# Transformer forward pass with feed-forward, pooling, differential, retention and cross mixers

A Trainium2 kernel in Tile, and a series of changes to it. Each change is traced through the code, then its result is given.

The kernel runs five gated feed-forward layers and four mixers over 256 tokens of width 1024, with the residual held as two 128-row tiles in `self.X`. `load` walks `stream_order`: a DMA on `nc.sync` fills one of three `raw` tiles, and ScalarE and VectorE split it into a float32r half `wh` and a remainder `wl`, so that a product is the sum of three partial products. Activations are split the same way into `act` tiles. Short results use the four PSUM banks of `pmm`; scores and long accumulations use the four of `pacc`. `defer` and `tick` place closures in the emitted code by an estimated TensorE clock, `until` pops them early when their data is needed, and Tile adds semaphores and slot waits.

## The inputs

The reference program's inputs, by name, type and shape:

~~~text
x: float32 [1, 256, 1024]
mem: float32 [1, 256, 1024]
norm_g: float32 [2, 3, 1024]
ffn_w_up: float32 [2, 2, 1024, 5632]
ffn_w_down: float32 [2, 2, 2816, 1024]
mem_norm_g: float32 [1024]
mem_w_kv: float32 [2, 1024, 1024]
pool_w_in: float32 [1, 1024, 1536]
pool_w_group: float32 [1, 4, 256, 256]
pool_scale: float32 [1, 1024]
pool_w_out: float32 [1, 1536, 1024]
diff_w_in: float32 [1, 1024, 3584]
diff_lambda: float32 [1, 4, 64]
diff_norm_g: float32 [1, 128]
diff_w_out: float32 [1, 1536, 1024]
mlstm_w_in: float32 [0, 1024, 4616]
mlstm_conv_w: float32 [0, 4, 2048]
mlstm_gate_b: float32 [0, 2, 4]
mlstm_norm_g: float32 [0, 1024]
mlstm_w_out: float32 [0, 1536, 1024]
gla_w_in: float32 [0, 1024, 3600]
gla_gate_w2: float32 [0, 16, 512]
gla_gate_b: float32 [0, 512]
gla_norm_g: float32 [0, 1024]
gla_w_out: float32 [0, 1536, 1024]
final_norm_g: float32 [1024]
mem_2: float32 [1, 256, 1024]
g_pre_mix_2: float32 [1, 1024]
w_in_2: float32 [1, 1024, 3072]
w_out_2: float32 [1, 1024, 1024]
g_post_mix_2: float32 [1, 1024]
g_pre_cross_2: float32 [1, 1024]
g_mem_2: float32 [1, 1024]
w_cq_2: float32 [1, 1024, 1024]
w_ckv_2: float32 [1, 1024, 2048]
w_co_2: float32 [1, 1024, 1024]
g_post_cross_2: float32 [1, 1024]
g_pre_ffn_2: float32 [1, 1024]
w_gate_up_2: float32 [1, 1024, 5632]
w_down_2: float32 [1, 2816, 1024]
g_post_ffn_2: float32 [1, 1024]
~~~

## The kernel

This version passes the check below.

~~~python
import heapq
import math
from contextlib import ExitStack
import numpy as np
import concourse.bass as bass
import concourse.bacc as _bacc
import concourse.tile as _tile
from concourse import mybir
from concourse.bass_utils import run_bass_kernel_spmd as _run
F32 = mybir.dt.float32
FR = mybir.dt.float32r
AF = mybir.ActivationFunctionType
OP = mybir.AluOpType
AX = mybir.AxisListType
P = 128
D = 1024
S = 256
DFF = 2816
NF = DFF // P
EPS = 1e-6
SUB_EPS = 1e-5
LAM_INIT = 0.8 - 0.6 * math.exp(-0.3 * 1)
TOK = (slice(0, 128), slice(128, 256))
BOTH = slice(0, 256)
class Operand:
    def __init__(self, slots, per=2):
        self.slots, self.per = slots, per
        self.done = set()
    def get(self, k, h, cols):
        return self.slots[k // self.per][:, k % self.per, h, cols]
    def both(self, k):
        return self.slots[k // self.per][:, k % self.per].rearrange("p h n -> p (h n)")
    def mark(self, ks, ts=(0, 1)):
        self.done.update((k, t) for k in ks for t in ts)
    def has(self, ks, ts=(0, 1)):
        return all((k, t) in self.done for k in ks for t in ts)
class Entries:
    def __init__(self, op):
        self.op = op
    def __setitem__(self, k, slot):
        self.op.slots[k // 2] = slot
        self.op.mark((k, k + 1))
def stream_order():
    def ffn(i, tail, head=HEAD):
        seq, done = [], 0
        for f in range(NF):
            seq.append((f"up{i}", f))
            while f >= head and done < NF // 2 - tail and 2 * done + 3 <= f:
                seq.append((f"down{i}", done))
                done += 1
        return seq + [(f"down{i}", j) for j in range(done, NF // 2)]
    run = lambda name, *idx: [(name, i) for i in idx]
    out = ffn(0, TAIL)
    out += run("kv0", 0, 1, 2, 3) + run("pool_w_in", 4, 5, 0, 1, 2, 3) + run("pool_w_group", 0)
    out += run("pool_w_out", 4, 5, 0, 1, 2, 3)
    out += run("kv1", 0) + ffn(1, TAIL) + run("kv1", 1) + ffn(2, TAIL)
    out += run("kv1", 2, 3) + run("diff_w_in", 8, 9, 10, 11, 12, 13, 0, 4, 1, 5, 2, 6, 3, 7)
    out += run("diff_w_out", 4, 5, 0, 1, 2, 3)
    out += ffn(3, TAIL, 4)
    out += run("w_in", 6, 7, 0, 1, 2, 3, 8, 9, 4, 5, 10, 11) + run("w_out", 0, 1, 2, 3)
    out += run("w_ckv", 0, 1, 2, 3) + run("w_cq", 0, 1, 2, 3) + run("w_ckv", 4, 5, 6, 7) + run("w_co", 0, 1, 2, 3)
    out += ffn(4, TAIL, 4)
    return out
HEAD = 2
TAIL = 3
LEAD = 4
DIFF_DELAY = 8.0
SEG = ((0, slice(0, 128)), (1, slice(128, 384)))
class Net:
    def __init__(self, ctx, tc, A, out):
        self.tc, self.nc, self.A, self.out = tc, tc.nc, A, out
        pool = lambda name, bufs, **kw: ctx.enter_context(tc.tile_pool(name=name, bufs=bufs, **kw))
        self.const = pool("const", 1)
        self.raws = pool("raws", 3)
        self.wsp = pool("wsp", 2 * LEAD)
        self.act = pool("act", 18)
        self.rows = pool("rows", 4)
        self.hrows = pool("hrows", 8)
        self.small = pool("small", 24)
        self.pacc = pool("pacc", 4, space=bass.MemoryType.PSUM)
        self.pmm = pool("pmm", 4, space=bass.MemoryType.PSUM)
        self.clock = 0.0
        self.pending, self.seq, self.polling = [], 0, False
        self.order = stream_order()
        self.ready, self.n_load, self.n_raw, self.n_used = [], 0, 0, 0
        self.raw_tiles = []
    def defer(self, dt, fn):
        self.seq += 1
        heapq.heappush(self.pending, (self.clock + dt, self.seq, fn))
    def tick(self, us):
        self.clock += us
        if self.polling:
            return
        self.polling = True
        while self.pending and self.pending[0][0] <= self.clock:
            heapq.heappop(self.pending)[2]()
        self.polling = False
    def until(self, cond):
        polling, self.polling = self.polling, True
        while not cond():
            heapq.heappop(self.pending)[2]()
        self.polling = polling
    def aslot(self, shape=(P, 2, 2, 256)):
        return self.act.tile(list(shape), FR, name="aslot", tag="act")
    def operand(self, n):
        return Operand([self.aslot() for _ in range(n // 2)])
    def row(self, shape=(P, D)):
        return self.rows.tile(list(shape), F32, name="row", tag="row")
    def hrow(self, shape):
        return self.hrows.tile(list(shape), F32, name="hrow", tag="hrow")
    def sm(self, n):
        return self.small.tile([P, n], F32, name="sm", tag="sm")
    def bank(self):
        return self.pmm.tile([P, 512], F32, name="mm", tag="mm")
    def abank(self):
        return self.pacc.tile([P, 512], F32, name="acc", tag="acc")
    def advance(self, want):
        while self.n_load < min(want, len(self.order)):
            while self.n_raw < min(self.n_load + 3, len(self.order)):
                name, idx = self.order[self.n_raw]
                raw = self.raws.tile([P, 2048], F32, name="raw")
                self.nc.sync.dma_start(raw, self.A[name][idx])
                self.raw_tiles.append(raw)
                self.n_raw += 1
            raw = self.raw_tiles.pop(0)
            halves = []
            for i in range(2):
                src = raw[:, i * 1024:(i + 1) * 1024]
                wh = self.wsp.tile([P, 1024], FR, name="wh")
                wl = self.wsp.tile([P, 1024], FR, name="wl")
                self.nc.scalar.activation(wh, src, AF.Copy)
                self.nc.vector.tensor_tensor(wl, src, wh.bitcast(F32), op=OP.subtract)
                halves.append((wh, wl))
            self.ready.append(halves)
            self.n_load += 1
    def load(self, name, idx):
        assert self.order[self.n_used] == (name, idx), (self.order[self.n_used], name, idx)
        self.n_used += 1
        self.advance(self.n_used)
        return self.ready.pop(0)
    def mms(self, jobs, opened=False):
        n = len(jobs)
        for i, (ps, l, r) in enumerate(jobs):
            self.nc.tensor.matmul(ps, l, r, start=(i == 0 and not opened), stop=(i == n - 1), skip_group_check=True)
            self.tick(max(0.107, ps.shape[-1] / 2400.0))
    @staticmethod
    def three(ps, lh, ll, rh, rl):
        return [(ps, lh, rh), (ps, lh, rl), (ps, ll, rh)]
    def ws(self, halves, x, combined=True):
        self.until(lambda: x.has(range(8)))
        out = []
        for m in range(2):
            ps = self.bank()
            jobs = []
            for k in range(8):
                wh, wl = halves[k // 4]
                c = slice((k % 4) * 256 + m * 128, (k % 4) * 256 + m * 128 + 128)
                jobs += [(ps, wh[:, c], x.both(k)), (ps[:, 256:512], wl[:, c], x.get(k, 0, BOTH))]
            self.mms(jobs)
            out.append(self.combine(ps) if combined else ps)
        return out
    def combine(self, ps, dst=None):
        t = self.hrow([P, 256]) if dst is None else dst
        self.nc.scalar.copy(t, ps[:, 256:512])
        self.nc.vector.tensor_tensor(t, ps[:, 0:256], t, op=OP.add)
        return t
    def rows_proj(self, name, i0, x, sink):
        hv = [self.load(name, i0), self.load(name, i0 + 1)]
        for t in range(2):
            self.until(lambda: x.has(range(8), (t,)))
            ps = self.bank()
            jobs = []
            for k in range(8):
                wh, wl = hv[k // 4][(k % 4) // 2]
                c = slice((k % 2) * 512, (k % 2) * 512 + 512)
                jobs += self.three(ps, x.get(k, 0, TOK[t]), x.get(k, 1, TOK[t]), wh[:, c], wl[:, c])
            self.mms(jobs)
            sink(ps, t)
    def down(self, accs, halves, x, j, t, last):
        ks = (2 * j, 2 * j + 1)
        self.until(lambda: x.has(ks, (t,)))
        jobs = []
        for i, k in enumerate(ks):
            wh, wl = halves[i]
            xh, xl = x.get(k, 0, TOK[t]), x.get(k, 1, TOK[t])
            jobs += [(n, l, w) for l, w in ((xh, wh), (xh, wl), (xl, wh)) for n in range(2)]
        if last:
            jobs.sort(key=lambda job: job[0])
        for i, (n, l, w) in enumerate(jobs):
            st = (t, n) not in accs
            if st:
                accs[t, n] = self.abank()
            self.nc.tensor.matmul(accs[t, n], l, w[:, n * 512:(n + 1) * 512], start=st,
                                  stop=last and i in (5, 11), skip_group_check=True)
            self.tick(0.213)
    def split(self, src, hi, lo, scale=None):
        nc = self.nc
        if scale is None:
            nc.scalar.activation(hi, src, AF.Copy)
            nc.vector.tensor_tensor(lo, src, hi.bitcast(F32), op=OP.subtract)
        else:
            nc.scalar.activation(hi, src, AF.Copy, scale=scale)
            nc.vector.scalar_tensor_tensor(lo, src, scale, hi.bitcast(F32), op0=OP.mult, op1=OP.subtract)
    def gain(self, src):
        g = self.row()
        self.nc.sync.dma_start(g, src.partition_broadcast(P))
        return g
    def rstd(self, ms, n):
        rs = self.sm(n)
        half = self.mhalf if n == 1 else self.mhalf.to_broadcast([P, n])
        self.nc.gpsimd.tensor_tensor(rs, ms, half, op=OP.pow)
        return rs
    def meansq(self, src, junk):
        nc = self.nc
        ss = self.sm(2)
        for i in range(2):
            nc.scalar.activation(junk[i], src[i], AF.Square, scale=1.0 / 32.0, accum_out=ss[:, i:i + 1])
        ms = self.sm(1)
        nc.vector.scalar_tensor_tensor(ms, ss[:, 0:1], EPS, ss[:, 1:2], op0=OP.add, op1=OP.add)
        return self.rstd(ms, 1)
    def transpose_rows(self, y, dst, t, n, k0=0, scale=None):
        nc = self.nc
        for b in range(0, n, 4):
            ps = self.bank()
            m = min(4, n - b)
            for j in range(m):
                nc.tensor.transpose(ps[:, j * 128:(j + 1) * 128], y[:, (b + j) * 128:(b + j + 1) * 128], self.ident)
            self.tick(0.107 * m)
            for j in range(0, m, 2):
                s = dst.slots[(k0 + b + j) // 2]
                src = ps[:, j * 128:(j + 2) * 128].rearrange("p (k n) -> p k n", k=2)
                sc = scale(b + j) if callable(scale) else scale
                self.split(src, s[:, :, 0, TOK[t]], s[:, :, 1, TOK[t]], sc)
        dst.mark(range(k0, k0 + n), (t,))
    def norm_T(self, x, g, dst, t, delay=5.0):
        nc = self.nc
        y = self.row()
        yh = (y[:, 0:512], y[:, 512:1024])
        xh = (x[:, 0:512], x[:, 512:1024])
        rs = self.meansq(xh, yh)
        for i in range(2):
            nc.vector.scalar_tensor_tensor(yh[i], xh[i], rs, g[:, i * 512:(i + 1) * 512], op0=OP.mult, op1=OP.mult)
        self.defer(delay, lambda: self.transpose_rows(y, dst, t, 8))
    def resid(self, t, factor, accs):
        for n in range(2):
            c = slice(n * 512, n * 512 + 512)
            self.nc.vector.scalar_tensor_tensor(self.X[t][:, c], accs[t, n], factor, self.X[t][:, c],
                                                op0=OP.mult, op1=OP.add)
    def resid_norm(self, t, g, accs):
        nc = self.nc
        y, junk = self.row(), self.row()
        ss = self.sm(2)
        for n in range(2):
            c = slice(n * 512, n * 512 + 512)
            nc.scalar.activation(junk[:, c], accs[t, n], AF.Square, scale=1.0 / 32.0, accum_out=ss[:, n:n + 1])
            nc.vector.tensor_tensor(y[:, c], accs[t, n], g[:, c], op=OP.mult)
        ms = self.sm(1)
        nc.vector.scalar_tensor_tensor(ms, ss[:, 0:1], EPS, ss[:, 1:2], op0=OP.add, op1=OP.add)
        rs = self.rstd(ms, 1)
        for n in range(2):
            c = slice(n * 512, n * 512 + 512)
            nc.vector.scalar_tensor_tensor(self.X[t][:, c], y[:, c], rs, self.X[t][:, c], op0=OP.mult, op1=OP.add)
    def consts(self):
        nc, c = self.nc, self.const
        self.ident = c.tile([P, P], F32, name="ident")
        nc.gpsimd.memset(self.ident, 0.0)
        nc.gpsimd.affine_select(out=self.ident, in_=self.ident, compare_op=OP.not_equal, fill=1.0, base=0,
                                pattern=[[-1, P]], channel_multiplier=1)
        self.mhalf = c.tile([P, 1], F32, name="mhalf")
        nc.gpsimd.memset(self.mhalf, -0.5)
    def late_consts(self):
        nc, c = self.nc, self.const
        self.identr = c.tile([P, P], FR, name="identr")
        nc.scalar.activation(self.identr, self.ident, AF.Copy)
        for name in ("dist", "mask"):
            raw = self.hrow([P, 384])
            nc.sync.dma_start(raw, self.A["c_" + name])
            t = c.tile([P, 384], FR, name=name)
            nc.scalar.activation(t, raw, AF.Copy)
            setattr(self, name, t)
        self.rope = c.tile([P, 2, 160], F32, name="rope")
        nc.sync.dma_start(self.rope, self.A["c_rope"])
        self.cnt = c.tile([P, 64], F32, name="cnt")
        nc.sync.dma_start(self.cnt, self.A["c_cnt"])
        self.pscale = c.tile([P, 8], F32, name="pscale")
        nc.sync.dma_start(self.pscale, self.A["pool_scale"])
        dg = c.tile([P, 1], F32, name="dg")
        nc.sync.dma_start(dg, self.A["diff_norm_g"])
        self.dgain = c.tile([P, 1], F32, name="dgain")
        nc.vector.tensor_scalar(self.dgain, dg, 1.0 - LAM_INIT, None, op0=OP.mult)
        lp = self.hrow([P, 4, 64])
        nc.sync.dma_start(lp.rearrange("p a d -> p (a d)"), self.A["diff_lambda"].partition_broadcast(P))
        pr = self.hrow([P, 2, 64])
        for i in range(2):
            nc.vector.tensor_tensor(pr[:, i], lp[:, 2 * i], lp[:, 2 * i + 1], op=OP.mult)
        self.lsum = c.tile([P, 2], F32, name="lsum")
        nc.vector.tensor_reduce(self.lsum, pr, axis=AX.X, op=OP.add)
    def lam(self):
        nc = self.nc
        ex = self.sm(2)
        nc.scalar.activation(ex, self.lsum, AF.Exp)
        self.neglam = self.const.tile([P, 1], F32, name="neglam")
        nc.vector.tensor_tensor(self.neglam, ex[:, 1:2], ex[:, 0:1], op=OP.subtract)
        nc.vector.tensor_scalar(self.neglam, self.neglam, -LAM_INIT, None, op0=OP.add)
    def mem_norm(self, src, g_src):
        dst = self.operand(8)
        g = self.gain(g_src)
        for t in range(2):
            m = self.row()
            self.nc.sync.dma_start(m, src[TOK[t]])
            self.norm_T(m, g, dst, t)
        return dst
    def proj_T(self, name, i, x, dst, k0, scale=None):
        s = self.aslot()
        for m, y in enumerate(self.ws(self.load(name, i), x)):
            self.split(y, s[:, m, 0], s[:, m, 1], scale)
        assert len(dst.slots) == k0 // 2
        dst.slots.append(s)
        dst.mark((k0, k0 + 1))
    def values(self, name, i0, blocks, x, out):
        for n, b in enumerate(blocks):
            def sink(ps, t, b=b):
                s = self.aslot([P, 2, 512])
                self.split(ps, s[:, 0], s[:, 1])
                out[t, b] = s
            self.rows_proj(name, i0 + 2 * n, x, sink)
        return out
    def ffn(self, i, x, head=HEAD):
        nc = self.nc
        up, dn = f"up{i}", f"down{i}"
        hid = Operand([])
        accs = {}
        hv = [self.load(up, f) for f in range(head)]
        for f in range(0, head, 2):
            hid.slots.append(self.aslot())
        for t in range(2):
            self.until(lambda: x.has(range(8), (t,)))
            for f0 in range(0, head, 2):
                ps = self.bank()
                jobs = []
                for f in range(2):
                    for k in range(8):
                        wh, wl = hv[f0 + f][k // 4]
                        c = slice((k % 4) * 256, (k % 4) * 256 + 256)
                        jobs += self.three(ps[:, f * 256:(f + 1) * 256], x.get(k, 0, TOK[t]), x.get(k, 1, TOK[t]),
                                           wh[:, c], wl[:, c])
                self.mms(jobs)
                g, h = self.hrow([P, 2, P]), self.hrow([P, 2, P])
                p4 = ps.rearrange("p (f a n) -> p f a n", f=2, a=2)
                nc.scalar.activation(g, p4[:, :, 0], AF.Silu)
                nc.vector.tensor_tensor(h, g, p4[:, :, 1], op=OP.mult)
                self.defer(1.5, lambda h=h, t=t, f0=f0: self.transpose_rows(h.rearrange("p f n -> p (f n)"), hid, t,
                                                                            2, f0))
        nd, done = NF // 2, 0
        for f in range(head, NF):
            ps = self.ws(self.load(up, f), x)
            if f % 2 == 0:
                hid.slots.append(self.aslot())
            g, h = self.hrow([P, 256]), self.hrow([P, 256])
            nc.scalar.activation(g, ps[0], AF.Silu)
            nc.vector.tensor_tensor(h, g, ps[1], op=OP.mult)
            s = hid.slots[f // 2]
            self.split(h, s[:, f % 2, 0], s[:, f % 2, 1])
            hid.mark((f,))
            while done < nd - TAIL and 2 * done + 3 <= f:
                hd = self.load(dn, done)
                for t in range(2):
                    self.down(accs, hd, hid, done, t, False)
                done += 1
        tv = [(j, self.load(dn, j)) for j in range(done, nd)]
        def tail(t):
            for j, h in tv:
                self.down(accs, h, hid, j, t, j == nd - 1)
        return tail, accs
    def outproj(self, name, x, order, n_tail):
        accs = {}
        head, rest = order[:len(order) - n_tail], order[len(order) - n_tail:]
        for j in head:
            hd = self.load(name, j)
            for t in range(2):
                self.down(accs, hd, x, j, t, False)
        tv = [(j, self.load(name, j)) for j in rest]
        def tail(t):
            for j, h in tv:
                self.down(accs, h, x, j, t, j == rest[-1])
        return tail, accs
    def attn(self, q, k, nk, nd, value, served, dst, d0, delay=6.0):
        nc = self.nc
        H = 4
        pT = {}
        def rest(t, p):
            for b in range(0, H, 2):
                ps = self.bank()
                for hh in range(2):
                    for m in range(2):
                        j = hh * 2 + m
                        nc.tensor.transpose(ps[:, j * 128:(j + 1) * 128], p[:, b + hh, m * 128:(m + 1) * 128], self.ident)
                self.tick(0.428)
                for hh in range(2):
                    if (b + hh) not in pT:
                        pT[b + hh] = self.aslot()
                    s = pT[b + hh]
                    self.split(ps[:, hh * 256:(hh + 1) * 256].rearrange("p (m n) -> p m n", m=2),
                               s[:, 0, :, TOK[t]], s[:, 1, :, TOK[t]])
            if t == 1:
                self.defer(1.0, out)
        def out():
            if not served():
                self.defer(1.0, out)
                return
            for e in range(0, H * nd, 2):
                ps = self.bank()
                for i in range(2):
                    h, j = divmod(e + i, nd)
                    jobs = []
                    for m in range(2):
                        jobs += self.three(ps[:, i * 256:(i + 1) * 256], value(m, h, j, 0), value(m, h, j, 1),
                                           pT[h][:, 0, m, :], pT[h][:, 1, m, :])
                    self.mms(jobs, opened=i == 1)
                s = self.aslot()
                self.split(ps.rearrange("p (m n) -> p m n", m=2), s[:, :, 0], s[:, :, 1])
                dst[d0 + e] = s
        for t in range(2):
            p = self.row([P, H, 256])
            r, su, nm = self.sm(H), self.sm(H), self.sm(H)
            for b in range(H // 2):
                ps = self.abank()
                for hh in range(2):
                    h = 2 * b + hh
                    jobs = []
                    for j in range(nk):
                        e = h * nk + j
                        jobs += self.three(ps[:, hh * 256:(hh + 1) * 256], q.get(e, 0, TOK[t]), q.get(e, 1, TOK[t]),
                                           k.get(e, 0, BOTH), k.get(e, 1, BOTH))
                    self.mms(jobs, opened=hh == 1)
                nc.vector.tensor_reduce(nm[:, 2 * b:2 * b + 2], ps.rearrange("p (h m) -> p h m", h=2), axis=AX.X,
                                        op=OP.max, negate=True)
                for hh in range(2):
                    h = 2 * b + hh
                    nc.scalar.activation(p[:, h], ps[:, hh * 256:(hh + 1) * 256], AF.Exp, bias=nm[:, h:h + 1],
                                         accum_out=su[:, h:h + 1])
            nc.vector.reciprocal(r, su)
            for h in range(H):
                nc.vector.tensor_scalar(p[:, h], p[:, h], r[:, h:h + 1], None, op0=OP.mult)
            self.defer(delay, lambda t=t, p=p: rest(t, p))
    def pool_group(self, ps, g):
        nc = self.nc
        w = 2 << g
        u = self.row([P, 2, 272])
        nc.vector.memset(u[:, :, 0:16], 0.0)
        for m in range(2):
            self.combine(ps[m], u[:, m, 16:272])
        cur = u
        for i in range(g + 1):
            d = 1 << i
            lo = 16 - (w - 2 * d)
            nxt = self.row([P, 2, 272])
            nc.vector.tensor_tensor(nxt[:, :, lo:272], cur[:, :, lo:272], cur[:, :, lo - d:272 - d], op=OP.add)
            cur = nxt
        for m in range(2):
            nc.vector.tensor_tensor(cur[:, m, 16:16 + w], cur[:, m, 16:16 + w], self.cnt[:, 16 * g:16 * g + w],
                                    op=OP.mult)
        pl = self.hrow([P, 2, 256])
        nc.vector.scalar_tensor_tensor(pl, cur[:, :, 16:272], 1.0 / w, u[:, :, 16:272], op0=OP.mult, op1=OP.subtract)
        s = self.aslot()
        self.split(pl, s[:, :, 0], s[:, :, 1])
        return s
    def pool_mixer(self, h, kT, v):
        x = Operand({})
        xq = Operand([])
        for i in range(2):
            self.proj_T("pool_w_in", 4 + i, h, xq, 2 * i, 128 ** -0.5)
        xo = Entries(x)
        self.attn(xq, kT, 1, 1, lambda m, hh, j, l: v[m, 0][:, l, hh * 128:(hh + 1) * 128], lambda: True, xo, 8)
        pooled = []
        for g in range(4):
            pooled.append(self.pool_group(self.ws(self.load("pool_w_in", g), h, False), g))
        hv = self.load("pool_w_group", 0)
        def group(g):
            s = self.aslot()
            pg = Operand([pooled[g]])
            for m in range(2):
                ps = self.bank()
                jobs = []
                for c in range(2):
                    w0 = ((g % 2) * 2 + c) * 256 + m * 128
                    wh, wl = hv[g // 2]
                    jobs += [(ps, wh[:, w0:w0 + 128], pg.both(c)),
                             (ps[:, 256:512], wl[:, w0:w0 + 128], pg.get(c, 0, BOTH))]
                self.mms(jobs)
                self.split(self.combine(ps), s[:, m, 0], s[:, m, 1], self.pscale[:, 2 * g + m:2 * g + m + 1])
            xo[2 * g] = s
        group(0)
        group(1)
        group(2)
        self.defer(4.0, lambda: group(3))
        return self.outproj("pool_w_out", x, [4, 5, 0, 1, 2, 3], 3)
    def causal_softmax(self, ps):
        nc = self.nc
        e = self.hrow([P, 384])
        nm, su, r = self.sm(2), self.sm(2), self.sm(2)
        for t, sl in SEG:
            nc.vector.tensor_reduce(nm[:, t:t + 1], ps[:, sl], axis=AX.X, op=OP.max, negate=True)
            nc.scalar.activation(e[:, sl], ps[:, sl], AF.Exp, bias=nm[:, t:t + 1], accum_out=su[:, t:t + 1])
        nc.vector.reciprocal(r, su)
        return e, r
    def head_scores(self, ps, bias, q, k, idx, c):
        rs = slice(64 * c, 64 * c + 64)
        self.mms([(ps[:, 0:384], bias[0], bias[1])])
        for t, (o0, n) in ((0, (0, 128)), (1, (128, 256))):
            qh, ql = (q.slots[idx // 2][rs, idx % 2, l, TOK[t]] for l in range(2))
            kh, kl = (k.slots[idx // 2][rs, idx % 2, l, 0:n] for l in range(2))
            self.mms(self.three(ps[:, o0:o0 + n], qh, ql, kh, kl), opened=True)
    def causal_T(self, w):
        ps = self.bank()
        for b in range(3):
            self.nc.tensor.transpose(ps[:, b * 128:(b + 1) * 128], w[:, b * 128:(b + 1) * 128], self.ident)
        self.tick(0.321)
        s = self.aslot([P, 2, 384])
        self.split(ps[:, 0:384], s[:, 0], s[:, 1])
        return s
    def head_norm(self, ob, eps):
        nc = self.nc
        o4 = ob.rearrange("p (a d) -> p a d", a=4)
        sq = self.hrow([P, 4, 128])
        nc.scalar.activation(sq, o4, AF.Square, scale=128 ** -0.5)
        ss = self.sm(4)
        nc.vector.tensor_reduce(ss, sq, axis=AX.X, op=OP.add)
        nc.vector.tensor_scalar(ss, ss, eps, None, op0=OP.add)
        rs = self.rstd(ss, 4)
        on = self.hrow([P, 4, 128])
        nc.vector.tensor_tensor(on, o4, rs[:, :, None].to_broadcast([P, 4, 128]), op=OP.mult)
        return on
    def diff_scores(self, j, q, k, v, xo):
        nc = self.nc
        rows = []
        for hh in range(2):
            h = 2 * j + hh
            slope = self.hrows.tile([P, P], FR, name="slope", tag="slope", bufs=2)
            nc.scalar.activation(slope, self.ident, AF.Copy, scale=-(2.0 ** -(h + 1)))
            er = []
            for c in range(2):
                ps = self.abank()
                self.head_scores(ps, (slope, self.dist), q, k, hh, c)
                er.append(self.causal_softmax(ps))
            (e0, r0), (e1, r1) = er
            c1 = self.sm(2)
            nc.vector.tensor_scalar(c1, r1, self.neglam, None, op0=OP.mult)
            for t, sl in SEG:
                nc.vector.tensor_scalar(e1[:, sl], e1[:, sl], c1[:, t:t + 1], None, op0=OP.mult)
                nc.vector.scalar_tensor_tensor(e0[:, sl], e0[:, sl], r0[:, t:t + 1], e1[:, sl], op0=OP.mult, op1=OP.add)
            rows.append(e0)
        def rest():
            wT = [self.causal_T(w) for w in rows]
            self.defer(1.5, lambda: pv(wT))
        def pv(wT):
            ob = self.bank()
            for hh in range(2):
                h = 2 * j + hh
                vc = slice((h % 4) * 128, (h % 4) * 128 + 128)
                for t in range(2):
                    jobs = []
                    for kt in range(t + 1):
                        a = (t + kt) * 128
                        vt = v[kt, h // 4]
                        o = ob[:, t * 256 + hh * 128:t * 256 + hh * 128 + 128]
                        jobs += self.three(o, wT[hh][:, 0, a:a + 128], wT[hh][:, 1, a:a + 128], vt[:, 0, vc], vt[:, 1, vc])
                    self.mms(jobs, opened=hh + t > 0)
            on = self.head_norm(ob, SUB_EPS)
            self.defer(4.0, lambda: fin(on))
        def fin(on):
            s = self.aslot()
            ps = self.bank()
            for a in range(4):
                nc.tensor.transpose(ps[:, a * 128:(a + 1) * 128], on[:, a], self.ident)
            self.tick(0.428)
            for t in range(2):
                self.split(ps[:, t * 256:(t + 1) * 256].rearrange("p (h n) -> p h n", h=2), s[:, :, 0, TOK[t]],
                           s[:, :, 1, TOK[t]], self.dgain)
            xo[2 * j] = s
        self.defer(DIFF_DELAY, rest)
    def diff_mixer(self, h, kT, mv):
        v = self.values("diff_w_in", 8, (0, 1), h, {})
        x = Operand({})
        xo = Entries(x)
        xq = Operand([])
        for i in range(2):
            self.proj_T("diff_w_in", 12 + i, h, xq, 2 * i, 128 ** -0.5)
        self.lam()
        self.attn(xq, kT, 1, 1, lambda m, hh, jj, l: mv[m, 0][:, l, hh * 128:(hh + 1) * 128], lambda: True, xo, 8)
        for j in range(4):
            q, k = Operand([]), Operand([])
            self.proj_T("diff_w_in", j, h, q, 0, 0.125)
            self.proj_T("diff_w_in", 4 + j, h, k, 0)
            self.defer(1.0, lambda j=j, q=q, k=k: self.diff_scores(j, q, k, v, xo))
        return self.outproj("diff_w_out", x, [4, 5, 0, 1, 2, 3], 3)
    def rotate(self, x, cos, sin, dims):
        nc = self.nc
        half = dims // 2
        v = x.rearrange("p (h d) -> p h d", d=64)[:, :, 0:dims]
        xc, xs = self.hrow([P, 8, dims]), self.hrow([P, 8, dims])
        nc.vector.tensor_tensor(xc, v, cos[:, None, :].to_broadcast([P, 8, dims]), op=OP.mult)
        nc.vector.tensor_tensor(xs, v, sin[:, None, :].to_broadcast([P, 8, dims]), op=OP.mult)
        nc.vector.tensor_tensor(v[:, :, 0:half], xc[:, :, 0:half], xs[:, :, half:dims], op=OP.add)
        nc.vector.tensor_tensor(v[:, :, half:dims], xc[:, :, half:dims], xs[:, :, 0:half], op=OP.add)
    def rope_proj(self, i0, h, cos, sin, dims, scale, delay):
        dst = self.operand(4)
        def sink(ps, t):
            y = self.hrow([P, 512])
            self.nc.scalar.copy(y, ps)
            self.rotate(y, self.rope[:, t, cos], self.rope[:, t, sin], dims)
            self.defer(delay, lambda: self.transpose_rows(y, dst, t, 4, 0, scale))
        self.rows_proj("w_in", i0, h, sink)
        return dst
    def moba_scores(self, j, q, k, v, mo):
        nc = self.nc
        rows = []
        for c in range(2):
            ps = self.abank()
            self.head_scores(ps, (self.identr, self.mask), q, k, j, c)
            e, r = self.causal_softmax(ps)
            for t, sl in SEG:
                nc.vector.tensor_scalar(e[:, sl], e[:, sl], r[:, t:t + 1], None, op0=OP.mult)
            rows.append(e)
        def rest():
            for c in range(2):
                pT = self.causal_T(rows[c])
                self.defer(1.2, lambda c=c, pT=pT: pv(c, pT))
        def pv(c, pT):
            ob = self.bank()
            vc = slice(j * 128, (j + 1) * 128)
            for kt, src, o in ((0, slice(0, 256), ob[:, 0:256]), (1, slice(256, 384), ob[:, 128:256])):
                vt = v[kt, 0]
                self.mms(self.three(o, vt[:, 0, vc], vt[:, 1, vc], pT[:, 0, src], pT[:, 1, src]), opened=kt == 1)
            rs = slice(64 * c, 64 * c + 64)
            s = mo.slots[j // 2]
            self.split(ob[rs, 0:256], s[rs, j % 2, 0], s[rs, j % 2, 1])
            self.moba_parts += 1
            if c == 1:
                mo.mark((j,))
        return rest
    def block2_mixer(self, h):
        nc = self.nc
        sl = lambda a, n: slice(a, a + n)
        x = Operand({})
        xo = Entries(x)
        rqk = self.rope_proj(6, h, sl(32, 64), sl(96, 64), 64, lambda a: 0.125 if a else None, 3.0)
        q = self.rope_proj(0, h, sl(0, 16), sl(16, 16), 16, 0.125, 2.0)
        k = self.rope_proj(2, h, sl(0, 16), sl(16, 16), 16, None, 2.0)
        self.until(lambda: rqk.has(range(4)))
        dec = self.row([P, 4, 256])
        nc.sync.dma_start(dec.rearrange("p h n -> p (h n)"), self.A["c_decay"])
        AT = []
        for hd in range(4):
            rs = slice(64 * (hd % 2), 64 * (hd % 2) + 64)
            ps = self.abank()
            for kt, c0, o in ((0, 0, ps[:, 0:256]), (1, 128, ps[:, 256:384])):
                qh, ql = (rqk.slots[0][rs, hd // 2, l, c0:256] for l in range(2))
                kh, kl = (rqk.slots[1][rs, hd // 2, l, TOK[kt]] for l in range(2))
                self.mms(self.three(o, kh, kl, qh, ql), opened=kt == 1)
            a = self.hrow([P, 384])
            nc.vector.tensor_tensor(a[:, 0:256], ps[:, 0:256], dec[:, hd], op=OP.mult)
            nc.vector.tensor_tensor(a[:, 256:384], ps[:, 256:384], dec[:, hd, 0:128], op=OP.mult)
            s = self.aslot([P, 2, 384])
            self.split(a, s[:, 0], s[:, 1])
            AT.append(s)
        mo, ro = Operand([self.aslot() for _ in range(2)]), self.operand(4)
        rv, mv, on = {}, {}, {}
        self.values("w_in", 8, (0,), h, rv)
        def ret_out(t):
            ob = self.bank()
            for hd in range(4):
                vc = slice(hd * 128, (hd + 1) * 128)
                jobs = []
                for kt in range(t + 1):
                    a = (128 * t) if kt == 0 else 256
                    jobs += self.three(ob[:, vc], AT[hd][:, 0, a:a + 128], AT[hd][:, 1, a:a + 128],
                                       rv[kt, 0][:, 0, vc], rv[kt, 0][:, 1, vc])
                self.mms(jobs, opened=hd > 0)
            on[t] = self.head_norm(ob, EPS)
        self.until(lambda: q.has(range(4)) and k.has(range(4)))
        self.moba_parts = 0
        rest = [self.moba_scores(j, q, k, mv, mo) for j in range(2)]
        self.defer(1.5, lambda: ret_out(0))
        self.defer(3.0, lambda: ret_out(1))
        self.defer(5.0, lambda: rest.append(self.moba_scores(2, q, k, mv, mo)))
        self.defer(7.0, lambda: rest.append(self.moba_scores(3, q, k, mv, mo)))
        self.values("w_in", 4, (0,), h, mv)
        self.until(lambda: len(rest) == 4)
        for j in range(4):
            self.defer(1.0 + 3.0 * j, rest[j])
        def sink_g(ps, t):
            gate = self.hrow([P, 512])
            nc.scalar.activation(gate, ps, AF.Silu)
            yf = on[t].rearrange("p h d -> p (h d)")
            nc.vector.tensor_tensor(yf, yf, gate, op=OP.mult)
            self.defer(3.0, lambda: self.transpose_rows(yf, ro, t, 4))
        self.rows_proj("w_in", 10, h, sink_g)
        y = Operand(mo.slots + ro.slots)
        y.has = lambda ks, ts=(0, 1): all((mo if kk < 4 else ro).has((kk % 4,), ts) for kk in ks)
        return self.outproj("w_out", y, [0, 1, 2, 3], 4)
    def cross(self, h, kT, mT):
        q = Operand([])
        for i in range(4):
            self.proj_T("w_cq", i, h, q, 2 * i, 256 ** -0.5)
        v = {}
        x = Operand({})
        value = lambda m, hh, j, l: v[m, hh // 2][:, l, (hh % 2) * 256 + j * 128:(hh % 2) * 256 + j * 128 + 128]
        self.attn(q, kT, 2, 2, value, lambda: len(v) == 4, Entries(x), 0, delay=12.0)
        self.values("w_ckv", 4, (0, 1), mT, v)
        return self.outproj("w_co", x, [0, 1, 2, 3], 4)
    def program(self):
        nc, A = self.nc, self.A
        self.X = [self.const.tile([P, D], F32, name=f"X{t}") for t in range(2)]
        for t in range(2):
            nc.sync.dma_start(self.X[t], A["x"][TOK[t]])
        self.consts()
        def boundary(tail, accs, post, g_src, delay=6.0):
            g = self.gain(g_src)
            dst = self.operand(8)
            for t in range(2):
                tail(t)
                post(t, accs)
                self.norm_T(self.X[t], g, dst, t, delay)
            return dst
        half = lambda t, a: self.resid(t, 0.5, a)
        full = lambda t, a: self.resid(t, 1.0, a)
        g = self.gain(A["norm_g"][0])
        x = self.operand(8)
        for t in range(2):
            self.norm_T(self.X[t], g, x, t)
        tail, accs = self.ffn(0, x)
        self.late_consts()
        mT = self.mem_norm(A["mem"], A["mem_norm_g"])
        x = boundary(tail, accs, half, A["norm_g"][1])
        self.until(lambda: mT.has(range(8)))
        kT = Operand([])
        for i in range(2):
            self.proj_T("kv0", i, mT, kT, 2 * i)
        v = self.values("kv0", 2, (0,), mT, {})
        tail, accs = self.pool_mixer(x, kT, v)
        x = boundary(tail, accs, full, A["norm_g"][2])
        kT = Operand([])
        self.proj_T("kv1", 0, mT, kT, 0)
        tail, accs = self.ffn(1, x)
        x = boundary(tail, accs, half, A["norm_g"][3])
        self.proj_T("kv1", 1, mT, kT, 2)
        tail, accs = self.ffn(2, x)
        x = boundary(tail, accs, half, A["norm_g"][4])
        v = self.values("kv1", 2, (0,), mT, {})
        tail, accs = self.diff_mixer(x, kT, v)
        x = boundary(tail, accs, full, A["norm_g"][5])
        tail, accs = self.ffn(3, x, 4)
        def fin(t, accs):
            self.resid(t, 0.5, accs)
            y = self.row()
            xt = self.X[t]
            rs = self.meansq((xt[:, 0:512], xt[:, 512:1024]), (y[:, 0:512], y[:, 512:1024]))
            nc.vector.scalar_tensor_tensor(xt, xt, rs, gf, op0=OP.mult, op1=OP.mult)
        gf = self.gain(A["final_norm_g"])
        x = boundary(tail, accs, fin, A["g_pre_mix"], 10.0)
        tail, accs = self.block2_mixer(x)
        mT = self.mem_norm(A["mem_2"], A["g_mem"])
        gp = self.gain(A["g_post_mix"])
        x = boundary(tail, accs, lambda t, a: self.resid_norm(t, gp, a), A["g_pre_cross"], 10.0)
        self.until(lambda: mT.has(range(8)))
        kT = Operand([])
        for i in range(4):
            self.proj_T("w_ckv", i, mT, kT, 2 * i)
        tail, accs = self.cross(x, kT, mT)
        gp2 = self.gain(A["g_post_cross"])
        x = boundary(tail, accs, lambda t, a: self.resid_norm(t, gp2, a), A["g_pre_ffn"], 10.0)
        tail, accs = self.ffn(4, x, 4)
        gp3 = self.gain(A["g_post_ffn"])
        for t in range(2):
            tail(t)
            self.resid_norm(t, gp3, accs)
            nc.sync.dma_start(self.out[TOK[t]], self.X[t])
def _stationary(w, cols=None):
    n = w.shape[1] // 256
    return np.ascontiguousarray(w.reshape(8, P, n, 256).transpose(2, 1, 0, 3)).reshape(n, P, 2048)
def _gate_up(w):
    return np.ascontiguousarray(w.reshape(8, P, 2, NF, P).transpose(3, 1, 0, 2, 4)).reshape(NF, P, 2048)
def _down(w):
    n = w.shape[0] // 256
    return np.ascontiguousarray(w.reshape(n, 2, P, D).transpose(0, 2, 1, 3)).reshape(n, P, 2048)
def _rows(w):
    n = w.shape[1] // 512
    return np.ascontiguousarray(w.reshape(2, 4, P, n, 512).transpose(3, 0, 2, 1, 4)).reshape(2 * n, P, 2048)
def _cat(*a):
    return np.concatenate(a, axis=0)
def _tables():
    f = np.float32
    p = np.arange(P)[:, None]
    far = np.float32(2.0 ** 100)
    c0, c1 = np.arange(128)[None], np.arange(256)[None]
    d = np.concatenate([p - c0, p + 128 - c1], axis=1)
    dist = np.where(d >= 0, d.astype(f), far).astype(f)
    mask = np.where(d >= 0, f(0), -far).astype(f)
    pos = np.arange(S, dtype=f)[:, None]
    inv_m = np.power(f(500000.0), -np.arange(8, dtype=f) * f(2.0) / f(16)).astype(f)
    inv_r = (f(1.0) / np.power(f(10000.0), np.linspace(0.0, 1.0, 32, dtype=f))).astype(f)
    cols = []
    for inv in (inv_m, inv_r):
        ang = (pos * inv[None]).astype(f)
        co, si = np.cos(ang).astype(f), np.sin(ang).astype(f)
        cols += [co, co, si, -si]
    rope = np.concatenate(cols, axis=1).reshape(2, P, 160).transpose(1, 0, 2)
    cnt = np.ones((4, 16), f)
    for g in range(4):
        w = 2 << g
        cnt[g, :w] = f(w) / np.minimum(np.arange(1, w + 1), w).astype(f)
    cnt = np.broadcast_to(cnt.reshape(1, 64), (P, 64))
    lg = np.log(1.0 - np.power(2.0, -5.0 - np.arange(4, dtype=np.float64)))
    df = np.arange(256)[None, None, :] - np.arange(P)[:, None, None]
    dec = np.where(df >= 0, np.exp(lg[None, :, None] * np.maximum(df, 0)), 0.0).astype(f).reshape(P, 1024)
    c = np.ascontiguousarray
    return {"c_dist": c(dist), "c_mask": c(mask), "c_rope": c(rope), "c_cnt": c(cnt), "c_decay": c(dec)}
def kernel(**inputs):
    a = {k: np.asarray(v) for k, v in inputs.items()}
    c = np.ascontiguousarray
    ins = {"x": c(a["x"][0]), "mem": c(a["mem"][0]), "mem_2": c(a["mem_2"][0]),
           "norm_g": c(a["norm_g"].reshape(6, D)), "mem_norm_g": a["mem_norm_g"], "final_norm_g": a["final_norm_g"],
           "pool_scale": c(a["pool_scale"].reshape(8, P).T), "diff_norm_g": c(a["diff_norm_g"].reshape(P, 1)),
           "diff_lambda": c(a["diff_lambda"].reshape(256))}
    for n in ("g_post_mix", "g_pre_mix", "g_pre_cross", "g_mem", "g_post_cross", "g_pre_ffn", "g_post_ffn"):
        ins[n] = c(a[n + "_2"].reshape(D))
    for l in range(2):
        for i in range(2):
            ins[f"up{2 * l + i}"] = _gate_up(a["ffn_w_up"][l, i])
            ins[f"down{2 * l + i}"] = _down(a["ffn_w_down"][l, i])
        kvw = a["mem_w_kv"][l]
        ins[f"kv{l}"] = _cat(_stationary(kvw[:, :512]), _rows(kvw[:, 512:]))
    ins["up4"] = _gate_up(a["w_gate_up_2"][0])
    ins["down4"] = _down(a["w_down_2"][0])
    ins["pool_w_in"] = _stationary(a["pool_w_in"][0])
    ins["pool_w_group"] = c(a["pool_w_group"][0].reshape(4, 2, P, 256).transpose(2, 0, 1, 3)).reshape(1, P, 2048)
    ins["pool_w_out"] = _down(a["pool_w_out"][0])
    dw = a["diff_w_in"][0]
    ins["diff_w_in"] = _cat(_stationary(dw[:, :2048]), _rows(dw[:, 2048:3072]), _stationary(dw[:, 3072:]))
    ins["diff_w_out"] = _down(a["diff_w_out"][0])
    ins["w_in"] = _rows(a["w_in_2"][0])
    ins["w_out"] = _down(a["w_out_2"][0])
    ins["w_cq"] = _stationary(a["w_cq_2"][0])
    ckv = a["w_ckv_2"][0]
    ins["w_ckv"] = _cat(_stationary(ckv[:, :1024]), _rows(ckv[:, 1024:]))
    ins["w_co"] = _down(a["w_co_2"][0])
    ins.update(_tables())
    nc = _bacc.Bacc("TRN2", target_bir_lowering=False, num_devices=1)
    A = {k: nc.dram_tensor(k, v.shape, mybir.dt.from_np(v.dtype), kind="ExternalInput").ap() for k, v in ins.items()}
    out = nc.dram_tensor("out", [S, D], F32, kind="ExternalOutput").ap()
    with _tile.TileContext(nc) as tc:
        with ExitStack() as ctx:
            Net(ctx, tc, A, out).program()
    res = _run(nc, [ins], core_ids=[0])
    return res.results[0]["out"].reshape(1, S, D)
~~~

## The check

Each version is built for the chip and then run in the instruction-level simulator with its race detector on. The run must end, and the outputs must be finite and agree with the reference within bounds. A version can fail by a data race (a PSUM bank conflict among them), a semaphore race, a deadlock, NaN or inf, wrong values, a read of memory that it has not written, or a refusal by the build. The simulator fills memory that was never written with NaN and refuses most reads of bytes that still belong to an earlier tile. Tile gives a tile its slot at its first write; tiles of one tag take their slots in the order in which the code first writes them, while other ready work may be reordered; a deadlock over slots is found when the kernel is built.

## Change 1, to the kernel above

~~~diff
--- before.py
+++ after.py
@@ -698,7 +698,7 @@
         self.rows_proj("w_in", 10, h, sink_g)
         y = Operand(mo.slots + ro.slots)
         y.has = lambda ks, ts=(0, 1): all((mo if kk < 4 else ro).has((kk % 4,), ts) for kk in ks)
-        return self.outproj("w_out", y, [0, 1, 2, 3], 4)
+        return self.outproj("w_out", y, [0, 1, 2, 3], 3)
     def cross(self, h, kT, mT):
         q = Operand([])
         for i in range(4):
@@ -708,7 +708,7 @@
         value = lambda m, hh, j, l: v[m, hh // 2][:, l, (hh % 2) * 256 + j * 128:(hh % 2) * 256 + j * 128 + 128]
         self.attn(q, kT, 2, 2, value, lambda: len(v) == 4, Entries(x), 0, delay=12.0)
         self.values("w_ckv", 4, (0, 1), mT, v)
-        return self.outproj("w_co", x, [0, 1, 2, 3], 4)
+        return self.outproj("w_co", x, [0, 1, 2, 3], 3)
     def program(self):
         nc, A = self.nc, self.A
         self.X = [self.const.tile([P, D], F32, name=f"X{t}") for t in range(2)]
~~~

The last argument of `outproj` for `w_out` and `w_co` goes from 4 to 3, so block 0 is multiplied for both token tiles before `tail` is returned. Two things are to be checked: whether the four `pacc` banks opened in the head stay free of other claims until the residual reads them, and whether the `row` tiles of `resid_norm` and `norm_T` still get slots with the shorter tail.

With `n_tail` 3, `head` is `[0]` and `rest` is `[1, 2, 3]`. The two head `down` calls open `accs[0, 0]` to `accs[1, 1]`, one 2 KiB bank each, which is all of `pacc`. The retention and `moba_scores` banks come earlier, since `self.until(lambda: len(rest) == 4)` precedes `outproj`, and `attn` takes its score banks before the value projection. Until the residual no other code calls `abank()`: the transposes, those of `mem_norm` included, and any deferred `pv` take `bank()` from `pmm`, and `gain` takes no bank. The four banks stay unclaimed.

`tail(1)` ticks 3 × 12 × 0.213 = 7.668 µs, under the delay 10.0, so token tile 0's transposes are written after the second `resid_norm`. There the four `row` slots hold the post gain, `g`, tile 0's normed row and the second `junk`. `y` needs a slot. `junk` has no reader and is freed by its second Square, which reads `accs[1, 1]` and not `y`, so it can be placed ahead of the blocked write. `y` takes that slot. The last normed row is written after the post gain's last read and takes its slot.

Verdict: it passes the check.

Result: the version passed the check.

## Change 2, to the kernel above

~~~diff
--- before.py
+++ after.py
@@ -64,6 +64,7 @@
 HEAD = 2
 TAIL = 3
 LEAD = 4
+AHEAD = 2
 DIFF_DELAY = 8.0
 SEG = ((0, slice(0, 128)), (1, slice(128, 384)))
 class Net:
@@ -136,7 +137,7 @@
     def load(self, name, idx):
         assert self.order[self.n_used] == (name, idx), (self.order[self.n_used], name, idx)
         self.n_used += 1
-        self.advance(self.n_used)
+        self.advance(self.n_used + AHEAD)
         return self.ready.pop(0)
     def mms(self, jobs, opened=False):
         n = len(jobs)
@@ -851,6 +852,7 @@
     out = nc.dram_tensor("out", [S, D], F32, kind="ExternalOutput").ap()
     with _tile.TileContext(nc) as tc:
         with ExitStack() as ctx:
+            ctx.enter_context(tc.manual_schedule())
             Net(ctx, tc, A, out).program()
     res = _run(nc, [ins], core_ids=[0])
     return res.results[0]["out"].reshape(1, S, D)
~~~

The change makes `load` convert weights two entries beyond the one it returns, and builds the kernel under `tc.manual_schedule()`. Two things are to be checked: whether each raw DMA on `nc.sync` waits only for conversions that can run before it, and whether every `wh` and `wl` slot written ahead is freed by matmuls that need nothing issued later on the converting engines.

Before converting entry k, `advance` fetches entry k+2 into the `raw` slot last used by entry k-1. Both halves of k-1 are converted earlier in the code, so that DMA waits directly on nothing behind it.

`wsp` has 8 `wh` slots, enough for four entries. At the end of `ffn(0)` the loads of ups 20 and 21 have converted downs 8 and 9. The three loads that build `tv` then convert down 10, `kv0` 0 and `kv0` 1. The first four of these entries fill the 8 slots, so ScalarE's copy for `kv0` 1 waits for down 8, which `tail(1)` reads last.

`tc.manual_schedule()` keeps each engine in written order. In `tail(0)`, 24 matmuls tick 5.112 µs, past `mem_norm`'s 5.0, so the memory transposes stand on TensorE before `tail(1)`. Their rows need the `AF.Square` of `meansq`, behind the waiting copy on ScalarE; the Trainium skill's page "PSUM — Partial Sum Buffer" calls that queue strict FIFO. The copy waits for `tail(1)`, `tail(1)` for the transposes, the transposes for the Square, and the Square for the copy.

Verdict: it deadlocks.

Result: the version deadlocked.

~~~text
DeadlockException: Deadlock detected!
Tile wh_1746 (needed by I-1748, InstActivation from kernel.py::132) is waiting for a slot of tag 'wh' (without tag= or offset=, a tile's tag is its name) of pool 'wsp' (bufs=8); all of that tag's slots are held by wh_1613, wh_1617, wh_1670, wh_1674, wh_1726, wh_1730, wh_1736, wh_1740.
If the tiles on a line above must be live at the same time, raise bufs= for their tag or give some of them another tag.
  line 853, in kernel: with _tile.TileContext(nc) as tc:
~~~

## Change 3, to the kernel above

~~~diff
--- before.py
+++ after.py
@@ -64,6 +64,10 @@
 HEAD = 2
 TAIL = 3
 LEAD = 4
+HALF_GAP = 1.0
+REFILL = 1.5
+REFILL_GAP = 2.4
+MANUAL = True
 DIFF_DELAY = 8.0
 SEG = ((0, slice(0, 128)), (1, slice(128, 384)))
 class Net:
@@ -96,9 +100,11 @@
             heapq.heappop(self.pending)[2]()
         self.polling = False
     def until(self, cond):
+        while not cond():
+            self.step()
+    def step(self):
         polling, self.polling = self.polling, True
-        while not cond():
-            heapq.heappop(self.pending)[2]()
+        heapq.heappop(self.pending)[2]()
         self.polling = polling
     def aslot(self, shape=(P, 2, 2, 256)):
         return self.act.tile(list(shape), FR, name="aslot", tag="act")
@@ -114,30 +120,39 @@
         return self.pmm.tile([P, 512], F32, name="mm", tag="mm")
     def abank(self):
         return self.pacc.tile([P, 512], F32, name="acc", tag="acc")
-    def advance(self, want):
-        while self.n_load < min(want, len(self.order)):
-            while self.n_raw < min(self.n_load + 3, len(self.order)):
-                name, idx = self.order[self.n_raw]
-                raw = self.raws.tile([P, 2048], F32, name="raw")
-                self.nc.sync.dma_start(raw, self.A[name][idx])
-                self.raw_tiles.append(raw)
-                self.n_raw += 1
-            raw = self.raw_tiles.pop(0)
-            halves = []
-            for i in range(2):
-                src = raw[:, i * 1024:(i + 1) * 1024]
-                wh = self.wsp.tile([P, 1024], FR, name="wh")
-                wl = self.wsp.tile([P, 1024], FR, name="wl")
-                self.nc.scalar.activation(wh, src, AF.Copy)
-                self.nc.vector.tensor_tensor(wl, src, wh.bitcast(F32), op=OP.subtract)
-                halves.append((wh, wl))
-            self.ready.append(halves)
-            self.n_load += 1
+    def convert(self):
+        while self.n_raw < min(self.n_load + 3, len(self.order)):
+            name, idx = self.order[self.n_raw]
+            raw = self.raws.tile([P, 2048], F32, name="raw")
+            self.nc.sync.dma_start(raw, self.A[name][idx])
+            self.raw_tiles.append(raw)
+            self.n_raw += 1
+        if self.n_load == len(self.order):
+            return
+        raw = self.raw_tiles.pop(0)
+        halves = []
+        self.n_load += 1
+        self.ready.append(halves)
+        def half(i):
+            src = raw[:, i * 1024:(i + 1) * 1024]
+            wh = self.wsp.tile([P, 1024], FR, name="wh")
+            wl = self.wsp.tile([P, 1024], FR, name="wl")
+            self.nc.scalar.activation(wh, src, AF.Copy)
+            self.nc.vector.tensor_tensor(wl, src, wh.bitcast(F32), op=OP.subtract)
+            halves.append((wh, wl))
+        half(0)
+        self.defer(HALF_GAP, lambda: half(1))
     def load(self, name, idx):
         assert self.order[self.n_used] == (name, idx), (self.order[self.n_used], name, idx)
         self.n_used += 1
-        self.advance(self.n_used)
-        return self.ready.pop(0)
+        while not self.ready:
+            self.step()
+        h = self.ready.pop(0)
+        self.until(lambda: len(h) == 2)
+        return h
+    def release(self, n=1):
+        for i in range(n):
+            self.defer(REFILL + i * REFILL_GAP, self.convert)
     def mms(self, jobs, opened=False):
         n = len(jobs)
         for i, (ps, l, r) in enumerate(jobs):
@@ -158,6 +173,7 @@
                 jobs += [(ps, wh[:, c], x.both(k)), (ps[:, 256:512], wl[:, c], x.get(k, 0, BOTH))]
             self.mms(jobs)
             out.append(self.combine(ps) if combined else ps)
+        self.release()
         return out
     def combine(self, ps, dst=None):
         t = self.hrow([P, 256]) if dst is None else dst
@@ -175,6 +191,8 @@
                 c = slice((k % 2) * 512, (k % 2) * 512 + 512)
                 jobs += self.three(ps, x.get(k, 0, TOK[t]), x.get(k, 1, TOK[t]), wh[:, c], wl[:, c])
             self.mms(jobs)
+            if t:
+                self.release(2)
             sink(ps, t)
     def down(self, accs, halves, x, j, t, last):
         ks = (2 * j, 2 * j + 1)
@@ -193,6 +211,8 @@
             self.nc.tensor.matmul(accs[t, n], l, w[:, n * 512:(n + 1) * 512], start=st,
                                   stop=last and i in (5, 11), skip_group_check=True)
             self.tick(0.213)
+        if t:
+            self.release()
     def split(self, src, hi, lo, scale=None):
         nc = self.nc
         if scale is None:
@@ -345,6 +365,8 @@
                         jobs += self.three(ps[:, f * 256:(f + 1) * 256], x.get(k, 0, TOK[t]), x.get(k, 1, TOK[t]),
                                            wh[:, c], wl[:, c])
                 self.mms(jobs)
+                if t:
+                    self.release(2)
                 g, h = self.hrow([P, 2, P]), self.hrow([P, 2, P])
                 p4 = ps.rearrange("p (f a n) -> p f a n", f=2, a=2)
                 nc.scalar.activation(g, p4[:, :, 0], AF.Silu)
@@ -490,6 +512,8 @@
                 self.mms(jobs)
                 self.split(self.combine(ps), s[:, m, 0], s[:, m, 1], self.pscale[:, 2 * g + m:2 * g + m + 1])
             xo[2 * g] = s
+            if g == 3:
+                self.release()
         group(0)
         group(1)
         group(2)
@@ -712,8 +736,9 @@
     def program(self):
         nc, A = self.nc, self.A
         self.X = [self.const.tile([P, D], F32, name=f"X{t}") for t in range(2)]
-        for t in range(2):
-            nc.sync.dma_start(self.X[t], A["x"][TOK[t]])
+        nc.sync.dma_start(self.X[0], A["x"][TOK[0]])
+        g = self.gain(A["norm_g"][0])
+        nc.sync.dma_start(self.X[1], A["x"][TOK[1]])
         self.consts()
         def boundary(tail, accs, post, g_src, delay=6.0):
             g = self.gain(g_src)
@@ -725,10 +750,12 @@
             return dst
         half = lambda t, a: self.resid(t, 0.5, a)
         full = lambda t, a: self.resid(t, 1.0, a)
-        g = self.gain(A["norm_g"][0])
         x = self.operand(8)
-        for t in range(2):
-            self.norm_T(self.X[t], g, x, t)
+        self.norm_T(self.X[0], g, x, 0)
+        self.convert()
+        self.norm_T(self.X[1], g, x, 1)
+        for i in range(1, LEAD):
+            self.convert()
         tail, accs = self.ffn(0, x)
         self.late_consts()
         mT = self.mem_norm(A["mem"], A["mem_norm_g"])
@@ -851,6 +878,8 @@
     out = nc.dram_tensor("out", [S, D], F32, kind="ExternalOutput").ap()
     with _tile.TileContext(nc) as tc:
         with ExitStack() as ctx:
+            if MANUAL:
+                ctx.enter_context(tc.manual_schedule())
             Net(ctx, tc, A, out).program()
     res = _run(nc, [ins], core_ids=[0])
     return res.results[0]["out"].reshape(1, S, D)
~~~

The change replaces `advance` with `convert`, which splits weights in two halves, the second deferred, and is re-queued by `release`, reorders the startup loads, and enters `tc.manual_schedule()`. Two things are to be checked: whether each `raw` DMA reuses a slot whose two halves are read without waiting on work behind that DMA, and whether `release` queues a refill for every `wh`/`wl` pair that `load` needs.

The first `convert` fetches entries 0, 1 and 2 into the three `raw` slots, writes entry 0's `half(0)` and defers its `half(1)` by 1.0. The clock moves only in `tick`, and no matmul is written before the calls of `range(1, LEAD)`. The first of these finds `n_load` 1 and `n_raw` 3, so it issues entry 3's DMA. A slot returns only when both halves of entry 0, 1 or 2 have been read.

All four `half(0)` are written first; entry 0's `half(1)` is popped later, by `self.until(lambda: len(h) == 2)` in the first `load`. Under `tc.manual_schedule()` ScalarE follows the written order, and the Trainium skill's page "PSUM — Partial Sum Buffer" makes its queue strict FIFO. Entry 3's `half(0)` thus stands ahead of every `half(1)`, and it reads the tile that the DMA must fill. The DMA waits for a `half(1)`, and each `half(1)` waits behind that read.

The refill count is right: `ws`, `rows_proj`, `down`, the head and `group(3)` queue one `convert` per consumed entry. The build stops at startup, before any is needed.

Verdict: it deadlocks.

Result: the version deadlocked.

~~~text
DeadlockException: Deadlock detected!
Tile raw_131 (needed by I-132, InstDMACopy from kernel.py::127) is waiting for a slot of tag 'raw' (without tag= or offset=, a tile's tag is its name) of pool 'raws' (bufs=3); all of that tag's slots are held by raw_111, raw_113, raw_115.
If the tiles on a line above must be live at the same time, raise bufs= for their tag or give some of them another tag.
  line 879, in kernel: with _tile.TileContext(nc) as tc:
~~~

## Change 4, to the kernel above

~~~diff
--- before.py
+++ after.py
@@ -64,6 +64,10 @@
 HEAD = 2
 TAIL = 3
 LEAD = 4
+HALF_GAP = 1.0
+REFILL = 1.5
+REFILL_GAP = 2.4
+MANUAL = True
 DIFF_DELAY = 8.0
 SEG = ((0, slice(0, 128)), (1, slice(128, 384)))
 class Net:
@@ -96,9 +100,11 @@
             heapq.heappop(self.pending)[2]()
         self.polling = False
     def until(self, cond):
+        while not cond():
+            self.step()
+    def step(self):
         polling, self.polling = self.polling, True
-        while not cond():
-            heapq.heappop(self.pending)[2]()
+        heapq.heappop(self.pending)[2]()
         self.polling = polling
     def aslot(self, shape=(P, 2, 2, 256)):
         return self.act.tile(list(shape), FR, name="aslot", tag="act")
@@ -114,30 +120,45 @@
         return self.pmm.tile([P, 512], F32, name="mm", tag="mm")
     def abank(self):
         return self.pacc.tile([P, 512], F32, name="acc", tag="acc")
-    def advance(self, want):
-        while self.n_load < min(want, len(self.order)):
-            while self.n_raw < min(self.n_load + 3, len(self.order)):
-                name, idx = self.order[self.n_raw]
-                raw = self.raws.tile([P, 2048], F32, name="raw")
-                self.nc.sync.dma_start(raw, self.A[name][idx])
-                self.raw_tiles.append(raw)
-                self.n_raw += 1
-            raw = self.raw_tiles.pop(0)
-            halves = []
-            for i in range(2):
-                src = raw[:, i * 1024:(i + 1) * 1024]
-                wh = self.wsp.tile([P, 1024], FR, name="wh")
-                wl = self.wsp.tile([P, 1024], FR, name="wl")
-                self.nc.scalar.activation(wh, src, AF.Copy)
-                self.nc.vector.tensor_tensor(wl, src, wh.bitcast(F32), op=OP.subtract)
-                halves.append((wh, wl))
-            self.ready.append(halves)
-            self.n_load += 1
+    def fetch(self):
+        if self.n_raw < len(self.order):
+            name, idx = self.order[self.n_raw]
+            raw = self.raws.tile([P, 2048], F32, name="raw")
+            self.nc.sync.dma_start(raw, self.A[name][idx])
+            self.raw_tiles.append(raw)
+            self.n_raw += 1
+    def convert(self, now=False):
+        if self.n_load == len(self.order):
+            return
+        raw = self.raw_tiles.pop(0)
+        halves = []
+        self.n_load += 1
+        self.ready.append(halves)
+        def half(i):
+            src = raw[:, i * 1024:(i + 1) * 1024]
+            wh = self.wsp.tile([P, 1024], FR, name="wh")
+            wl = self.wsp.tile([P, 1024], FR, name="wl")
+            self.nc.scalar.activation(wh, src, AF.Copy)
+            self.nc.vector.tensor_tensor(wl, src, wh.bitcast(F32), op=OP.subtract)
+            halves.append((wh, wl))
+            if i:
+                self.fetch()
+        half(0)
+        if now:
+            half(1)
+        else:
+            self.defer(HALF_GAP, lambda: half(1))
     def load(self, name, idx):
         assert self.order[self.n_used] == (name, idx), (self.order[self.n_used], name, idx)
         self.n_used += 1
-        self.advance(self.n_used)
-        return self.ready.pop(0)
+        while not self.ready:
+            self.step()
+        h = self.ready.pop(0)
+        self.until(lambda: len(h) == 2)
+        return h
+    def release(self, n=1):
+        for i in range(n):
+            self.defer(REFILL + i * REFILL_GAP, self.convert)
     def mms(self, jobs, opened=False):
         n = len(jobs)
         for i, (ps, l, r) in enumerate(jobs):
@@ -158,6 +179,7 @@
                 jobs += [(ps, wh[:, c], x.both(k)), (ps[:, 256:512], wl[:, c], x.get(k, 0, BOTH))]
             self.mms(jobs)
             out.append(self.combine(ps) if combined else ps)
+        self.release()
         return out
     def combine(self, ps, dst=None):
         t = self.hrow([P, 256]) if dst is None else dst
@@ -175,6 +197,8 @@
                 c = slice((k % 2) * 512, (k % 2) * 512 + 512)
                 jobs += self.three(ps, x.get(k, 0, TOK[t]), x.get(k, 1, TOK[t]), wh[:, c], wl[:, c])
             self.mms(jobs)
+            if t:
+                self.release(2)
             sink(ps, t)
     def down(self, accs, halves, x, j, t, last):
         ks = (2 * j, 2 * j + 1)
@@ -193,6 +217,8 @@
             self.nc.tensor.matmul(accs[t, n], l, w[:, n * 512:(n + 1) * 512], start=st,
                                   stop=last and i in (5, 11), skip_group_check=True)
             self.tick(0.213)
+        if t:
+            self.release()
     def split(self, src, hi, lo, scale=None):
         nc = self.nc
         if scale is None:
@@ -345,6 +371,8 @@
                         jobs += self.three(ps[:, f * 256:(f + 1) * 256], x.get(k, 0, TOK[t]), x.get(k, 1, TOK[t]),
                                            wh[:, c], wl[:, c])
                 self.mms(jobs)
+                if t:
+                    self.release(2)
                 g, h = self.hrow([P, 2, P]), self.hrow([P, 2, P])
                 p4 = ps.rearrange("p (f a n) -> p f a n", f=2, a=2)
                 nc.scalar.activation(g, p4[:, :, 0], AF.Silu)
@@ -490,6 +518,8 @@
                 self.mms(jobs)
                 self.split(self.combine(ps), s[:, m, 0], s[:, m, 1], self.pscale[:, 2 * g + m:2 * g + m + 1])
             xo[2 * g] = s
+            if g == 3:
+                self.release()
         group(0)
         group(1)
         group(2)
@@ -712,8 +742,12 @@
     def program(self):
         nc, A = self.nc, self.A
         self.X = [self.const.tile([P, D], F32, name=f"X{t}") for t in range(2)]
-        for t in range(2):
-            nc.sync.dma_start(self.X[t], A["x"][TOK[t]])
+        nc.sync.dma_start(self.X[0], A["x"][TOK[0]])
+        g = self.gain(A["norm_g"][0])
+        self.fetch()
+        nc.sync.dma_start(self.X[1], A["x"][TOK[1]])
+        self.fetch()
+        self.fetch()
         self.consts()
         def boundary(tail, accs, post, g_src, delay=6.0):
             g = self.gain(g_src)
@@ -725,10 +759,12 @@
             return dst
         half = lambda t, a: self.resid(t, 0.5, a)
         full = lambda t, a: self.resid(t, 1.0, a)
-        g = self.gain(A["norm_g"][0])
         x = self.operand(8)
-        for t in range(2):
-            self.norm_T(self.X[t], g, x, t)
+        self.norm_T(self.X[0], g, x, 0)
+        self.convert(True)
+        self.norm_T(self.X[1], g, x, 1)
+        for i in range(1, LEAD):
+            self.convert(True)
         tail, accs = self.ffn(0, x)
         self.late_consts()
         mT = self.mem_norm(A["mem"], A["mem_norm_g"])
@@ -851,6 +887,8 @@
     out = nc.dram_tensor("out", [S, D], F32, kind="ExternalOutput").ap()
     with _tile.TileContext(nc) as tc:
         with ExitStack() as ctx:
+            if MANUAL:
+                ctx.enter_context(tc.manual_schedule())
             Net(ctx, tc, A, out).program()
     res = _run(nc, [ins], core_ids=[0])
     return res.results[0]["out"].reshape(1, S, D)
~~~

The change splits weight streaming into `fetch`, issued after a second half, and `convert`, immediate at startup and later queued by `release`, under `tc.manual_schedule()`. Two things are to be checked: whether every `wh` and `wl` slot is rewritten only after the matmuls reading it have been issued, and whether `raw_tiles` and `pending` hold an entry whenever `convert` or `step` pops one.

`release` follows an entry's last matmuls in `ws`, `rows_proj`, `down`, the head and `group(3)`, so rewrites of the 8 `wh` slots follow their readers. `raw_tiles` starts with three and each second half adds one; at most four loads are unreleased, so `load` finds a queued `convert`. Both places hold.

`hrow` in `block2_mixer` decides. No `rest[j]` is queued until all four `moba_scores` are written, so eight `e` tiles plus `on[0]` and `on[1]` make ten claims on 8 slots. The last two score calls pop by the first 24 value matmuls, before that bank's `split`. ScalarE, strict FIFO and in written order under `tc.manual_schedule()`, has the last `Exp` ahead of it.

TensorE runs on: two value banks, the gate bank and, after five gate matmuls, `causal_T(rows[0])` fill the four `pmm` slots. That transpose frees one `e` for the ninth claim. `causal_T(rows[1])` needs a fifth bank, yet all four await ScalarE reads behind that `Exp`, which awaits the `e` this transpose would free. The next `fetch` stands too, its `raw` slot awaiting a conversion behind the `Exp`.

Verdict: it deadlocks.

Result: the version deadlocked.

~~~text
DeadlockException: Deadlock detected!
Tile raw_10825 (needed by I-10826, InstDMACopy from kernel.py::127) is waiting for a slot of tag 'raw' (without tag= or offset=, a tile's tag is its name) of pool 'raws' (bufs=3); all of that tag's slots are held by raw_10452, raw_10567, raw_10624.
Tile mm_10796 (needed by I-10797, InstMatmult from kernel.py::547) is waiting for a slot of tag 'mm' (without tag= or offset=, a tile's tag is its name) of pool 'pmm' (bufs=4); all of that tag's slots are held by mm_10585, mm_10755, mm_10783, mm_10789.
[cut]
~~~
